# A change to a kernel

A Trainium2 kernel in raw Bass. Each change is traced through the code before it is run; then its result is given, and at the end why.

## The inputs

From the reference program:

~~~python
D_MODEL = 1024
BATCH = 1
SEQ = 512
DEPTH = 2
CHUNK = 64
N_META = 16
N_A_LAYERS = DEPTH // 2
N_B_LAYERS = DEPTH - N_A_LAYERS
D_RNN = 3 * D_MODEL // 2
N_LRU_BLOCKS = 16
LRU_BLOCK = D_RNN // N_LRU_BLOCKS
LRU_C = 8.0
CONV_A_WIDTH = 4
N_FOX_HEADS = 16
FOX_HEAD_DIM = D_MODEL // N_FOX_HEADS
Q_BLOCK = 128
D_FF = ((8 * D_MODEL // 3 + 255) // 256) * 256
CONV_F_WIDTH = 3
DN_ALPHA = (2 * DEPTH) ** 0.25
DN_BETA = (8 * DEPTH) ** -0.25
LN_EPS = 1e-5
HEAD_DIM = 64
NORM_EPS = 1e-6
D_FF_2 = 2752
A_HEADS = 6
A_WIDTH = 384
A_DECAY_LORA = 32
A_AAA_LORA = 32
A_GATE_LORA = 64
A_MV_LORA = 16
A_GN_EPS = 64e-5
A_SLAB = (384, 384, 384, 32, 32, 64)
A_IN = 1280
B_HEADS = 6
B_WIDTH = 384
B_KV_LATENT = 128
B_IDX_HEADS = 8
B_IDX_DIM = 64
B_TOPK_MAX = 256
B_QUERY_BLOCK = 128
B_SLAB = (384, 128, 512, 64, 8)
B_IN = 1096
C_HEADS = 4
C_WIDTH = 256
C_CHUNK = 128
C_ROPE_BASE = 10000.0
C_SLAB = (256, 256, 256, 256)
C_IN = 1024
D_MIX = 1024
N_IN = 3400
def setup_inputs(seed=0):
    out = dict(first_inputs(seed))
    for name, value in second_inputs(seed + 1).items():
        if name != "x":
            out[name + "_2"] = value
    return out
def setup_inputs(seed=0):
    import zlib
    import numpy as np
    out = dict(_drawn_inputs(seed))
    spreads = {}
    factors = {'a_b_r': 8.0,
     'a_b_i': 8.0,
     'f_conv_b': 3.07,
     'ffn1_norm_2': 3.091,
     'rwkv_w2_2': 2.676,
     'rwkv_a0_2': 2.773,
     'rwkv_k_k_2': 7.607,
     'rwkv_k_a_2': 4.726,
     'rwkv_ln_w_2': 5.591,
     'rwkv_ln_b_2': 8.0,
     'rwkv_vres_mu_2': 11.649,
     'rwkv_v0_2': 17.129,
     'dsa_kv_norm_2': 8.0,
     'ffn2_norm_2': 4.489,
     'final_norm_2': 7.888}
    for name, (base, spread) in spreads.items():
        noise = np.random.default_rng([zlib.crc32(name.encode()), seed]).standard_normal(out[name].shape)
        drawn = base * np.exp(spread * noise) if base else spread * noise
        out[name] = __import__('jax').numpy.asarray(drawn.astype(out[name].dtype))
    for name, factor in factors.items():
        out[name] = (out[name] * factor).astype(out[name].dtype)
    return out
~~~

## The kernel

This version passes the check below. Parts that the changes do not touch are left out, as marked.

~~~python
import concourse.bass as bass
from concourse import mybir
from contextlib import ExitStack, contextmanager
import math
import numpy as np
FP32 = mybir.dt.float32
FP32R = mybir.dt.float32r
ALU = mybir.AluOpType
ACT = mybir.ActivationFunctionType
AX = mybir.AxisListType
P = 128
D = 1024
KT = D // P
# ... lines 14 to 55 left out
def stage(nc, name, *signals):
    sems = {s: nc.alloc_semaphore(f"{name}_{s}") for s in signals}
    with nc.Block() as block:
        yield block, sems
    nc.clear_and_free_semaphores(list(sems.values()))
    nc.all_engine_barrier()
# ... lines 62 to 114 left out
def lru_stage(nc, m, d, following):
    a = m.lru
    G, U = N_RNN // 3, 2 * N_RNN
# ... lines 118 to 128 left out
    with stage(nc, "lru", "loaded0", "loaded1", "loaded2", "loaded3", "mix_loaded", "preloaded", "x_hi", "x_lo", "w_hi", *tokens, "vec_loaded", "const",
               "w_lo", "unit_done", "emptied", "convolved", "r_psum", "i_psum", "r_out", "i_out", "tanh_ready",
# ... lines 131 to 133 left out
        def _(sp):
            def load(u):
                if u >= 4:
                    sp.wait_ge(s["w_lo"], u - 3)
# ... lines 138 to 153 left out
            for slot, source in enumerate(following):
                sp.wait_ge(s["w_lo"], U + slot - 3)
# ... lines 156 to 172 left out
        def _(pe):
            def unit(u):
                pe.wait_ge(s["w_lo"], u + 1)
                if u >= 2:
                    pe.wait_ge(s["emptied"], u - 1)
                for h in range(2):
                    cols = slice(h * HALF, (h + 1) * HALF)
                    for k in range(KT):
# ... lines 181 to 183 left out
                        for n, (left, right) in enumerate(((m.ws.hi, m.xs.hi), (m.ws.hi, m.xs.lo), (m.ws.lo, m.xs.hi))):
# ... lines 185 to 187 left out
            def mix(g):
                pe.wait_ge(s["mix_lo"], g + 1)
                pe.wait_ge(s["c_lo"], 3 * g + 3)
                for j in range(3):
                    uses = [n for n, (k, to) in enumerate(pairs) if to == j]
                    for gate, (out, psum) in enumerate((("r_out", "r_psum"), ("i_out", "i_psum"))):
                        if 3 * g + j:
                            pe.wait_ge(s[out], 3 * g + j)
                        for h in range(2):
                            for n in uses:
                                w = slice((7 * gate + n) * P, (7 * gate + n + 1) * P)
                                t, cols = 3 * g + pairs[n][0], slice(h * HALF, (h + 1) * HALF)
                                for q, (left, right) in enumerate(((a.mix.hi, m.hid.hi), (a.mix.hi, m.hid.lo),
# ... lines 201 to 215 left out
        def _(act):
            def split_hi(u):
                act.wait_ge(s[f"loaded{u % 4}"], 16 * (u // 4) + 16)
                if u >= 3:
                    act.wait_ge(s["unit_done"], u - 2)
                nc.scalar.copy(m.ws.hi[:, u % 3, :], m.raw[:, u % 4, :]).then_inc(s["w_hi"], 1)
            def keep_rec(g, j):
# ... lines 223 to 226 left out
                nc.scalar.copy(S1.sbuf(pads[j][:, 3:3 + T1]), S1.psum(m.ps, 2 * (u % 2))).then_inc(s["emptied"], 1)
# ... lines 228 to 252 left out
            def round_convolved(g, j):
                t = 3 * g + j
                act.wait_ge(s["convolved"], t + 1)
                nc.scalar.copy(m.hid.hi[:, t, :], conv(g, j)).then_inc(s["c_hi"], 1)
            def round_mix(g):
                act.wait_ge(s["mix_loaded"], 16 * g + 16)
                nc.scalar.copy(a.mix.hi[:, :], a.raw[:, :]).then_inc(s["mix_hi"], 1)
            def round_hidden(g, j):
                t = 3 * g + j
                act.wait_ge(s["product"], t + 1)
                nc.scalar.copy(m.hid.hi[:, t, :], conv(g, j)).then_inc(s["hid_hi"], 1)
            split_hi(0)
            for k in range(KT):
                act.wait_ge(s[tokens[k]], 16)
                nc.scalar.copy(m.xs.hi[:, k, :], m.x[:, k, :]).then_inc(s["x_hi"], 1)
# ... lines 268 to 303 left out
        def _(dve):
            own = Own(dve, s["vec_own"])
            def split_lo(u):
                dve.wait_ge(s["w_hi"], u + 1)
                nc.vector.tensor_tensor(m.ws.lo[:, u % 3, :], m.raw[:, u % 4, :], m.ws.hi[:, u % 3, :].bitcast(FP32),
                                        ALU.subtract).then_inc(s["w_lo"], 1)
# ... lines 310 to 322 left out
            def rest_of_convolved(g, j):
                t = 3 * g + j
                dve.wait_ge(s["c_hi"], t + 1)
                nc.vector.tensor_tensor(m.hid.lo[:, t, :], conv(g, j), m.hid.hi[:, t, :].bitcast(FP32),
                                        ALU.subtract).then_inc(s["c_lo"], 1)
            def rest_of_mix(g):
                dve.wait_ge(s["mix_hi"], g + 1)
                nc.vector.tensor_tensor(a.mix.lo[:, :], a.raw[:, :], a.mix.hi[:, :].bitcast(FP32), ALU.subtract).then_inc(
# ... lines 331 to 350 left out
            def rest_of_hidden(g, j):
                t = 3 * g + j
                dve.wait_ge(s["hid_hi"], t + 1)
                nc.vector.tensor_tensor(m.hid.lo[:, t, :], conv(g, j), m.hid.hi[:, t, :].bitcast(FP32),
                                        ALU.subtract).then_inc(s["hid_lo"], 1)
            split_lo(0)
            for k in range(KT):
                dve.wait_ge(s["x_hi"], k + 1)
                nc.vector.tensor_tensor(m.xs.lo[:, k, :], m.x[:, k, :], m.xs.hi[:, k, :].bitcast(FP32),
                                        ALU.subtract).then_inc(s["x_lo"], 1)
# ... lines 361 to 418 left out
class Split:
    def __init__(self, hi, lo):
        self.hi, self.lo = hi, lo
class Rms:
# ... lines 423 to 430 left out
    def half_lo(self, dve, h, k):
        dve.wait_ge(self.s["x_hi"], KT * h + k + 1)
        self.nc.vector.scalar_tensor_tensor(self.m.xs.lo[:, k, self.half[h]], self.x(k)[:, self.half[h]],
                                            self.m.col(self.gain, k), self.m.xs.hi[:, k, self.half[h]].bitcast(FP32),
                                            ALU.mult, ALU.subtract).then_inc(self.s["x_lo"], 1)
    def split_hi(self, act, k):
        self.nc.scalar.activation(self.m.xs.hi[:, k, :], self.x(k), ACT.Copy, scale=self.m.col(self.gain, k)).then_inc(
            self.s["x_hi"], 1)
    def split_lo(self, dve, k):
        dve.wait_ge(self.s["x_hi"], self.split + k + 1)
        self.nc.vector.scalar_tensor_tensor(self.m.xs.lo[:, k, :], self.x(k), self.m.col(self.gain, k),
                                            self.m.xs.hi[:, k, :].bitcast(FP32), ALU.mult, ALU.subtract).then_inc(
            self.s["x_lo"], 1)
# ... lines 444 to 466 left out
class Stream:
    SIGNALS = ("loaded0", "loaded1", "loaded2", "loaded3", "w_hi", "w_lo", "unit_done")
    RAW, SLOTS = 4, 3
    def __init__(self, nc, m, s, units, homes=None):
        self.nc, self.m, self.s, self.units = nc, m, s, units
        self.n_hi = self.n_lo = 0
        self.homes = homes or {}
        self.ring = [u for u in range(len(units)) if u not in self.homes]
        self.turn = {u: n for n, u in enumerate(self.ring)}
    def place(self, u):
        w = slice(0, self.cols(u))
        if u in self.homes:
            return [half[:, w] for half in self.homes[u][:2]]
        return [half[:, self.turn[u] % self.SLOTS, w] for half in (self.m.ws.hi, self.m.ws.lo)]
    def freed(self, u):
        if u in self.homes:
            return self.homes[u][2]
# ... lines 484 to 487 left out
    def load_all(self, sp, preloaded=0, ahead_of=None, other=None):
        for u in range(preloaded):
            sp.sem_inc(self.s[f"loaded{u}"], 16)
        for u in range(preloaded, len(self.units)):
            if u >= self.RAW:
                sp.wait_ge(self.s["w_lo"], u - self.RAW + 1)
            if u == ahead_of:
                other()
            sp.dma_start(self.m.raw[:, u % self.RAW, 0:self.cols(u)], self.units[u]).then_inc(
                self.s[f"loaded{u % self.RAW}"], 16)
    def split_hi(self, act, upto):
        while self.n_hi < min(upto, len(self.units)):
            u = self.n_hi
            act.wait_ge(self.s[f"loaded{u % self.RAW}"], 16 * (u // self.RAW) + 16)
            if self.freed(u):
                act.wait_ge(self.s["unit_done"], self.freed(u))
            self.nc.scalar.copy(self.place(u)[0], self.m.raw[:, u % self.RAW, 0:self.cols(u)]).then_inc(self.s["w_hi"], 1)
            self.n_hi += 1
    def split_lo(self, dve, upto):
        while self.n_lo < min(upto, len(self.units)):
            u = self.n_lo
            hi, lo = self.place(u)
            dve.wait_ge(self.s["w_hi"], u + 1)
            self.nc.vector.tensor_tensor(lo, self.m.raw[:, u % self.RAW, 0:self.cols(u)], hi.bitcast(FP32),
                                         ALU.subtract).then_inc(self.s["w_lo"], 1)
            self.n_lo += 1
    def multiply(self, pe, u, bank, x, k0, start, stop, ready=None, tiles=None, both_halves=None):
        pe.wait_ge(self.s["w_lo"], u + 1)
        (hi, lo), n = self.place(u), self.cols(u) // P
        tiles = tiles or (0, n)
        for k in range(*tiles):
# ... lines 519 to 522 left out
            for q, (a, b) in enumerate(terms):
# ... lines 524 to 528 left out
class LayerNorm:
    SIGNALS = ("sum_psum", "sq_psum", "mean_ready", "mean_square", "var_ready", "std_ready", "rstd_ready", "centred",
# ... lines 531 to 554 left out
    def moments(self, dve, h):
# ... lines 556 to 561 left out
        self.nc.vector.scalar_tensor_tensor(self.squared[:, self.cols[h]], self.m.ps[:, 6 + h, 0:S1.width], 1.0 / D,
                                            self.rstd[:, self.cols[h]], ALU.mult, ALU.subtract).then_inc(
# ... lines 564 to 573 left out
    def scale(self, dve, h, k):
        x = self.x(h, k)
        self.nc.vector.tensor_tensor(x, x, self.mean[:, self.cols[h]], ALU.subtract).then_inc(self.s["centred"], 1)
        dve.wait_ge(self.s["centred"], self.scaled + KT * h + k + 1)
# ... lines 578 to 587 left out
    def rest(self, dve, h, k):
        if self.split:
            dve.wait_ge(self.s["x_ready"], self.tiles + KT * h + k + 1)
            self.nc.vector.tensor_tensor(self.xs.lo[:, k, self.cols[h]], self.x(h, k),
                                         self.xs.hi[:, k, self.cols[h]].bitcast(FP32), ALU.subtract).then_inc(self.s["x_lo"], 1)
# ... lines 593 to 619 left out
def part_two_memory(nc, m):
    def place(name, shape, at, dtype=FP32):
        return nc.alloc_sbuf_tensor_at(f"two_{name}", shape, dtype, offset=at)
    KB = 1024
    base = nc.sbuf_base
    behind = m.raw_at + 16 * KB
    rows = place("rows", [P, 4, SEQ], base + 16 * KB)
    m.xs = Split(place("x_hi", [P, KT, SEQ], base, FP32R), place("x_lo", [P, KT, SEQ], behind, FP32R))
    m.ws = Split(*[place(f"w_{n}", [P, 3, KT * P], behind + (16 + i * 12) * KB, FP32R) for i, n in enumerate(("hi", "lo"))])
    m.mid = [rows[:, j, :] for j in range(2)]
    m.acc, m.rstd = rows[:, 2, :], rows[:, 3, :]
    hidden = behind + 40 * KB
    m.spare = Split(*[place(f"spare_{n}", [P, KT * P], hidden + (44 + 16 + 4 * i) * KB, FP32R) for i, n in enumerate(("hi", "lo"))])
    m.hs = Split(*[place(f"h_{n}", [P, FT2, SEQ], hidden + i * 44 * KB, FP32R) for i, n in enumerate(("hi", "lo"))])
    m.low = place("low", [P, 10 * SEQ], hidden)
    m.other = place("other", [P, 16, SEQ], hidden + 20 * KB)
    misc = place("misc", [P, 4 * SEQ], hidden + 52 * KB)
    m.ret_v = misc[:, 0:2 * SEQ].rearrange("p (n f) -> p n f", f=256)
    m.values = [misc[:, (2 + f) * SEQ:(3 + f) * SEQ] for f in range(2)]
    m.reset = misc[:, 2 * SEQ:3 * SEQ]
# ... lines 640 to 645 stand in the diff
class Part:
    def __init__(self, kind, layer, gain, units, before):
        self.kind, self.layer, self.gain, self.units = kind, layer, gain, units
        self.u = before.u + len(before.units) if before else 0
        self.p = before.p + (before.kind != "mix_out") if before else 0
        self.h = before.h + FT2 * (before.kind == "ffn") if before else 0
        self.o = before.o + KT * (before.kind in ("ffn", "mix_out")) if before else 0
        self.first = before is None
def chain_parts(d, what):
    parts = []
    for kind, l, f in what:
        gain, units = {"ffn": lambda: (f"ffn{f}_norm{l}", swiglu_units(d[f"swi{f}_in"][l], d[f"swi{f}_out"][l])),
                       "mix_in": lambda: (f"mix_norm{l}", mix_units(d["mix_in"][l])),
                       "mix_out": lambda: (None, [d["mix_out"][l][t] for t in range(KT)]),
                       "final": lambda: ("final_norm", [])}[kind]()
        parts.append(Part(kind, l, gain, units, parts[-1] if parts else None))
    return parts
def chain_stage(nc, m, d, name, what, carried=False):
    x = lambda k: m.x[:, k, META:T1]
    parts = chain_parts(d, what)
    units = [u for part in parts for u in part.units]
    NO, NV, NR, GATE, TURN, INDEX = 15, 2, 10, 13, 17, 8
    REST = FT2 - 1
    N = NO + NV + NR
    rwkv = m.low.rearrange("p (n t) -> p n t", t=SEQ)
    pads = [m.work[:, j, 0:SEQ + 1] for j in range(4)]
    diff = [m.work[:, 4 + j, 0:SEQ] for j in range(4)]
    swapped = [m.wide[:, j * SEQ:(j + 1) * SEQ] for j in range(4)]
    cos, sin = m.keys[:, 0:SEQ], m.keys[:, SEQ:2 * SEQ]
    with stage(nc, name, *Stream.SIGNALS, *Rms.SIGNALS, "y_hi", "y_lo", "scaled", "silu_ready", "product", "hidden",
# ... lines 676 to 682 stand in the diff
        follows = [norm[i + 1] if i + 1 < len(parts) else None for i in range(len(parts))]
        @block.sync
        def _(sp):
            def turn_constants():
                sp.dma_start(m.keys[:, 0:2 * SEQ], d["ret_turn"]).then_inc(s["turn_loaded"], 16)
# ... lines 688 to 699 stand in the diff
                    sp.dma_start(d["out"][:, k, :], x(k)).then_inc(s["stored"], 16)
                sp.wait_ge(s["stored"], 16 * KT)
        @block.tensor
        def _(pe):
            def first_units(part, rms, banks):
                ready = (s["x_lo"], rms.split)
                if part.first:
                    st.multiply(pe, part.u, banks[0], m.xs, 0, True, True, ready)
                    st.multiply(pe, part.u + 1, banks[1], m.xs, 0, True, True)
                    rms.total(pe)
                    return
# ... lines 711 to 715 left out
            def halves(rms):
                def piece(u, h, k):
                    (hi, lo), w = st.place(u), slice(k * P, (k + 1) * P)
                    for q, (a, b) in enumerate(((hi, m.xs.hi), (hi, m.xs.lo), (lo, m.xs.hi))):
# ... lines 720 to 727 left out
                for u in range(1, 4):
                    pe.wait_ge(s["w_lo"], u + 1)
# ... lines 730 to 748 left out
            for part, rms in zip(parts, norm):
                if part.kind == "ffn":
                    if carried and part.first:
# ... lines 752 to 754 left out
                    for t in range(3 if carried and part.first else 1, FT2):
# ... lines 756 to 760 left out
                    for t in range(KT):
                        bank = out_bank(part, t)
                        for n, (a, b) in enumerate(THIRDS):
# ... lines 764 to 766 left out
                elif part.kind == "mix_out":
# ... lines 768 to 786 left out
        def _(act):
# ... lines 788 to 792 left out
            if carried:
                act.sem_inc(s["w_hi"], 1)
                st.n_hi = 1
# ... lines 796 to 807 left out
                ln.root(act, 1)
                tile(0, 4)
                st.split_hi(act, 4)
                for k in range(5, KT):
                    tile(0, k)
                st.split_hi(act, 5)
                for k in range(KT):
                    tile(1, k)
                for k in range(KT):
                    norm[0].square(act, k)
                    if k == 4:
# ... lines 819 to 827 stand in the diff
                    if k == 4:
                        st.split_hi(act, 1)
                    norm[0].split_hi(act, k)
                st.split_hi(act, 2)
                for k in range(KT):
                    norm[0].square(act, k)
                    if k == 3:
                        st.split_hi(act, 3)
            for part, rms, following in zip(parts, norm, follows):
                u = part.u
                if part.kind == "mix_out":
# ... lines 839 to 844 left out
                if part.kind == "ffn":
                    st.split_hi(act, u + 4)
                    for t in range(FT2):
# ... lines 848 to 852 left out
                        act.wait_ge(s["hidden"], part.h + t + 1)
                        nc.scalar.copy(m.hs.hi[rows, t, :], mid[rows, :]).then_inc(s["hidden_hi"], 1)
# ... lines 855 to 859 left out
                elif part.kind == "mix_in":
                    for v in range(N):
                        st.split_hi(act, u + v + 4)
                        if v == INDEX + 3:
                            act.wait_ge(s["emptied"], INDEX + 1)
                            act.wait_ge(s["own"], 5)
                            nc.scalar.copy(m.other[HD:P, INDEX, :], m.other[0:HD, INDEX, :]).then_inc(s["index_moved"], 1)
                            nc.scalar.copy(m.other[0:HD, NO, :], m.other[HD:P, NO, :]).then_inc(s["index_moved"], 1)
# ... lines 868 to 871 left out
                        if TURN <= v < TURN + 4:
                            i = v - TURN
                            act.wait_ge(s["emptied"], 9 + i + 1)
                            for q in range(4):
                                ins = nc.scalar.copy(swapped[i][32 * q:32 * q + 32, :],
# ... lines 877 to 879 left out
        def _(dve):
# ... lines 881 to 888 left out
            if carried:
                dve.sem_inc(s["w_lo"], 1)
                st.n_lo = 1
# ... lines 892 to 912 left out
                norm[0].half_lo(dve, 0, KT - 1)
                for k in range(KT):
                    ln.scale(dve, 1, k)
                    if k:
                        norm[0].half_lo(dve, 1, k - 1)
                    if k == 4:
                        st.split_lo(dve, 5)
                norm[0].half_lo(dve, 1, KT - 1)
                for k in range(KT):
                    norm[0].add(dve, k)
                    if k == 4:
# ... lines 924 to 932 stand in the diff
            else:
                for k in range(KT):
                    if k == 4:
                        st.split_lo(dve, 1)
                    norm[0].split_lo(dve, k)
                st.split_lo(dve, 2)
                for k in range(KT):
                    norm[0].add(dve, k)
                    if k == 3:
                        st.split_lo(dve, 3)
            for part, rms, following in zip(parts, norm, follows):
                u = part.u
                if part.kind == "mix_out":
# ... lines 946 to 953 left out
                if part.kind == "ffn":
                    st.split_lo(dve, u + 4)
                    for t in range(FT2):
# ... lines 957 to 970 left out
                        nc.vector.tensor_tensor(mid[rows, :], mid[rows, :], m.rstd[rows, :], ALU.mult).then_inc(
                            s["hidden"], 1)
# ... lines 973 to 975 left out
                        nc.vector.tensor_tensor(rest, mid[rows, :], m.hs.hi[rows, t, :].bitcast(FP32),
                                                ALU.subtract).then_inc(s["hidden_lo"], 1)
# ... lines 978 to 984 left out
                elif part.kind == "mix_in":
# ... lines 986 to 988 left out
                    for v in range(N):
# ... lines 990 to 1015 left out
                        if r >= 0:
                            pad = pads[r % 4]
                            dve.wait_ge(s["emptied"], v + 1)
                            own.then(nc.vector.tensor_tensor(diff[r % 4], pad[:, 0:SEQ], pad[:, 1:1 + SEQ], ALU.subtract))
                            own.wait()
                            nc.vector.scalar_tensor_tensor(rwkv[:, r, :], diff[r % 4], m.col(f"rwkv_mu{part.layer}", r),
# ... lines 1022 to 1028 left out
def attention_stage(nc, m, d, following):
# ... lines 1030 to 1034 left out
    APART = (9,)
    late_bank = lambda n: 7 if n in APART else 0
    place = lambda n: (m.early.hi, m.early.lo) if n == 0 else (m.ws.hi[:, (n - 1) % 3, :], m.ws.lo[:, (n - 1) % 3, :])
# ... lines 1038 to 1066 left out
    hidden = lambda t, hh: m.convs[:, 2 * (t % 2) + hh, :]
    soft, low, c = [at.forget[0:HEADS1, k, :] for k in range(3)]
    forget_bias = m.col("kv_f_b", 0, HEADS1)
    with stage(nc, "attend", "loaded0", "loaded1", "loaded2", "loaded3", "bias0", "bias1", "c_stored",
               "preloaded", "hidden", "shown", *[Carried.PREFIX + n for n in Carried.SIGNALS], "w_hi", "w_lo", "forget_psum",
# ... lines 1072 to 1077 left out
        def _(sp):
            def load(n):
                if n > 4:
                    sp.wait_ge(s_["w_lo"], n - 4)
# ... lines 1082 to 1090 left out
            for n in range(4):
                sp.sem_inc(s_[f"loaded{n}"], 16)
# ... lines 1093 to 1104 left out
            for slot, source in enumerate(following):
                sp.wait_ge(s_["w_lo"], 4 * PAIRS + slot - 4)
# ... lines 1107 to 1109 left out
        def _(pe):
            def forget(h, k):
                w = slice(k * HEADS1, (k + 1) * HEADS1)
                for q, (a, b) in enumerate(((m.forget_w.hi, m.xs.hi), (m.forget_w.hi, m.xs.lo), (m.forget_w.lo, m.xs.hi))):
# ... lines 1114 to 1116 left out
            def piece(unit, h, k, bank):
                (hi, lo), w = place(unit), slice(k * P, (k + 1) * P)
                for q, (a, b) in enumerate(((hi, m.xs.hi), (hi, m.xs.lo), (lo, m.xs.hi))):
# ... lines 1120 to 1123 left out
            def first_pair():
# ... lines 1125 to 1130 left out
                for q in range(1, 4):
                    pe.wait_ge(s_["w_lo"], q)
# ... lines 1133 to 1145 left out
            def chunk(n):
                pe.wait_ge(s_["w_lo"], n // 2)
# ... lines 1148 to 1259 left out
        def _(pool):
            blocks = lambda ap: ap[:, META:T1].rearrange("p (n f) -> p n f", f=QB)
            def hide(t):
# ... lines 1263 to 1265 left out
                for hh in range(2):
                    plain = at.bias[:, 2 * (t % 2) + hh, :]
                    nc.gpsimd.tensor_copy(hidden(t, hh)[:, 0:META], plain[:, 0:META]).then_inc(s_["hidden"], 1)
                    nc.gpsimd.tensor_tensor(blocks(hidden(t, hh)), blocks(plain),
                                            m.causal[:, :].unsqueeze(1).broadcast_to([P, NQ, QB]), ALU.add).then_inc(
                        s_["hidden"], 1)
            def show(s):
                t, i = s // NQ, s % NQ
                for hh in range(2):
                    pool.wait_ge(s_["masked"], 2 * s + hh + 1)
                    if i == 0 and hh == 0:
                        pool.wait_ge(s_["hidden"], 4 * t + 4)
                    nc.gpsimd.tensor_copy(hidden(t, hh)[:, queries(i)], at.bias[:, 2 * (t % 2) + hh, queries(i)]).then_inc(
# ... lines 1279 to 1286 left out
        def _(act):
            def split_hi(n):
                act.wait_ge(s_[f"loaded{n % 4}"], 16 * (n // 4) + 16)
                if n >= 4:
                    act.wait_ge(s_["chunk_psum"], n + 2 if n < 7 else 2 * (n - 2))
                nc.scalar.copy(place(n)[0], m.raw[:, n % 4, :]).then_inc(s_["w_hi"], 1)
            def empty(n):
# ... lines 1294 to 1298 left out
                nc.scalar.copy(dst[:, halves[h]], m.ps[:, bank, 0:HALF]).then_inc(s_["chunk_out"], 1)
# ... lines 1300 to 1315 left out
            def keep_turned(s, hh):
# ... lines 1317 to 1319 left out
                ins = nc.scalar.copy(at.probT[:, hh, 0:full], m.ps[:, turned_bank(use), 0:full])
                if i < LAST:
                    rest = slice(full, full + QB + (META if i == 0 else 0))
                    ins = nc.scalar.copy(at.probT[0:META, hh, rest], m.ps[0:META, turned_bank(use), rest])
                ins.then_inc(s_["turn_out"], 1)
            def keep_values(t):
                use, j = value_turns(t), t % 2
                if t < PAIRS:
                    act.wait_ge(s_["turned"], use + 1)
                    nc.scalar.copy(v[j][:, 0:4, :], m.ps[:, turned_bank(use), :].rearrange("p (n f) -> p n f", f=P)).then_inc(
# ... lines 1330 to 1332 left out
                if t:
                    ins = nc.scalar.copy(at.rest[0:META, :, :], m.ps[0:META, turned_bank(use), P:3 * P].rearrange(
                        "p (n f) -> p n f", f=P))
                if t < PAIRS:
                    ins = nc.scalar.copy(v[j][0:META, 4, :], m.ps[0:META, turned_bank(use), 0:P])
                ins.then_inc(s_["turn_out"], 1)
            def round_out(t):
                act.wait_ge(s_["out_done"], NQ * (t + 1))
                nc.scalar.copy(m.outs.hi[:, t, :], at.attended[:, t % 2, :]).then_inc(s_["out_hi"], 1)
# ... lines 1342 to 1398 left out
        def _(dve):
            def split_lo(n):
                hi, lo = place(n)
                dve.wait_ge(s_["w_hi"], n)
                nc.vector.tensor_tensor(lo, m.raw[:, n % 4, :], hi.bitcast(FP32), ALU.subtract).then_inc(s_["w_lo"], 1)
            def stabilise(s):
# ... lines 1405 to 1408 left out
                for hh in range(2):
                    dve.wait_ge(s_["scored"], 2 * s + hh + 1)
                    if i == 0:
                        dve.wait_ge(s_["hidden"], 4 * t + 2 * hh + 2)
                    else:
                        dve.wait_ge(s_["shown"], 2 * (LAST * t + i - 1) + hh + 1)
                    nc.vector.tensor_tensor_reduce(out=logits(s, hh)[:, 0:nk], in0=scores[hh][:, 0:nk], in1=hidden(t, hh)[:, 0:nk],
# ... lines 1416 to 1456 left out
            def rest_of_out(t):
                dve.wait_ge(s_["out_hi"], t + 1)
                nc.vector.tensor_tensor(m.outs.lo[:, t, :], at.attended[:, t % 2, :], m.outs.hi[:, t, :].bitcast(FP32),
                                        ALU.subtract).then_inc(s_["out_lo"], 1)
# ... lines 1461 to 1493 left out
            own.then(nc.vector.tensor_tensor(low, low, soft, ALU.subtract))
# ... lines 1495 to 1517 left out
def part_one_memory(nc, m):
    at = -(-nc.sbuf_base // 32) * 32
    def place(name, shape, dtype=FP32, where=None):
        nonlocal at
        t = nc.alloc_sbuf_tensor_at(f"one_{name}", shape, dtype, offset=at if where is None else where)
        if where is None:
            at += -(-math.prod(shape[1:]) // 8) * 32
        return t
    row = T1 * 4
    m.xs = Split(place("x_hi", [P, KT, T1], FP32R), place("x_lo", [P, KT, T1], FP32R))
    m.raw_at = at
    m.raw = place("raw", [P, 4, KT * P])
    m.ws = Split(place("w_hi", [P, 3, KT * P], FP32R), place("w_lo", [P, 3, KT * P], FP32R))
    hi = at
    m.hs = Split(place("h_hi", [P, FT, T1], FP32R), place("h_lo", [P, FT, T1], FP32R))
    lo = hi + FT * row
# ... lines 1534 to 1537 left out
    m.hid = Split(place("hid_hi", [P, N_RNN, T1], FP32R, hi), place("hid_lo", [P, N_RNN, T1], FP32R, lo))
# ... lines 1539 to 1543 left out
    a.mix = Split(place("lru_mix_hi", [P, 14 * P], FP32R, work + 14 * P * 4), place("lru_mix_lo", [P, 14 * P], FP32R, work))
# ... lines 1545 to 1547 left out
    for l, (rows, units, width) in enumerate(((N_RNN, 2 * KEPT_TILES[0], 6 * P), (KT, KEPT_TILES[1], KT * P))):
# ... lines 1549 to 1551 left out
        m.kept_for.append((Split(*kept), Split(*gate)))
    m.early = Split(*[place(f"early_{n}", [P, KT * P], FP32R, work + i * 4 * KT * P) for i, n in enumerate(("hi", "lo"))])
    forget = work + 4 * 4 * (T1 + 4) + 2 * row
    m.forget_raw = place("forget_raw", [P, KT * HEADS1], FP32, forget)
    m.forget_w = Split(*[place(f"forget_w_{n}", [P, KT * HEADS1], FP32R, forget + (i + 1) * 4 * KT * HEADS1)
                         for i, n in enumerate(("hi", "lo"))])
    m.outs = Split(place("out_hi", [P, KT, T1], FP32R, hi), place("out_lo", [P, KT, T1], FP32R, lo))
# ... lines 1559 to 1579 left out
def layer_stage(nc, m, d, l, following):
# ... lines 1581 to 1583 left out
    OU = len(out_units)
    U2 = OU + IN
    hidden = m.hid if l == 0 else m.outs
    spans = ((0, 6), (6, 12)) if l == 0 else ((0, 8),)
    G = len(spans)
    APART = (KEPT_TILES[l], 1)
# ... lines 1590 to 1596 left out
    ahead = (((4, 5), (6, 7), (8, 9), (11, 13), (15, 16)), ((3, 4), (5, 6), (7, 8), (9, 10)))[l]
# ... lines 1598 to 1605 left out
    with stage(nc, f"layer{l}", *Stream.SIGNALS, *LayerNorm.SIGNALS, "preloaded", "half_done", "out_ready", "summed", "square",
               "squares_summed", "own", "warm", "early_loaded", "early_hi", "early_lo", "forget_loaded", "evacuated", "emptied", "convolved", "pads_free", "gelu", "product", "hidden_hi",
               "hidden_lo") as (block, s):
        homes = {OU - G * APART[0] + n: (m.kept.hi[:, n, :], m.kept.lo[:, n, :], 0) for n in range(G * APART[0])}
        homes[EXTRA] = (m.kept_gate.hi, m.kept_gate.lo, OU - G * (APART[0] - 1) if l == 0 else 0)
        st = Stream(nc, m, s, units, homes)
# ... lines 1612 to 1617 left out
        def _(sp):
            st.load_all(sp, 4)
# ... lines 1620 to 1622 left out
            for slot, source in enumerate(following):
                sp.wait_ge(s["w_lo"], len(units) - 3 + slot)
# ... lines 1625 to 1627 left out
        def _(pe):
            def product(u, h, bank, src, k0, k, start, stop):
                hi, lo = st.place(u)
                w = slice(k * P, (k + 1) * P)
                for q, (a, b) in enumerate(((hi, src.hi), (hi, src.lo), (lo, src.hi))):
# ... lines 1633 to 1635 left out
            def multiply(u, bank, src, k0, start, stop, halves=(0, 1), tiles=None):
                pe.wait_ge(s["w_lo"], u + 1)
# ... lines 1638 to 1642 left out
            def output(p, u, src, parts):
# ... lines 1644 to 1647 left out
                for t in range(first_apart[p]):
                    to = bank(t, 0)
                    for n, (a, b) in enumerate(parts):
                        if p and t == 0:
                            pe.wait_ge(s["hidden_lo"], b)
                        multiply(u + len(parts) * t + n, to, src, a, n == 0, n == len(parts) - 1).then_inc(s["unit_done"], 1)
                for t in apart[p]:
                    to = bank(t, 0)
                    for n, (a, b) in enumerate(parts):
                        ins = multiply(u + len(parts) * t + n, to, src, a, n == 0, n == len(parts) - 1, (0,))
                    ins.then_inc(s["half_done"], 1)
                for t in apart[p]:
                    to = bank(t, 1)
                    for n, (a, b) in enumerate(parts):
                        multiply(u + len(parts) * t + n, to, src, a, n == 0, n == len(parts) - 1, (1,)).then_inc(
# ... lines 1663 to 1665 left out
            output(0, 0, hidden, spans)
            for h in range(2):
                for k in range(KT):
                    pe.wait_ge(s["x_lo"], KT * h + k + 1)
                    for u in range(4 - h):
                        if h == 0 and k == 0:
                            pe.wait_ge(s["w_lo"], OU + u + 1)
# ... lines 1673 to 1685 left out
        def _(act):
# ... lines 1687 to 1694 left out
            for t in range(first_apart[0]):
                st.split_hi(act, ahead[t][0])
                square(0, t)
                st.split_hi(act, ahead[t][1])
            nc.scalar.activation(m.stat[:, 0:1], m.eps[:, 0:1], ACT.Sqrt).then_inc(s["warm"], 1)
            for n, t in enumerate(apart[0]):
# ... lines 1701 to 1715 left out
            for t in range(FT):
# ... lines 1717 to 1722 left out
                nc.scalar.copy(S1.sbuf(pads[j][0][:, 2:2 + T1]), S1.psum(m.ps, 4 * j)).then_inc(s["evacuated"], 1)
                nc.scalar.copy(S1.sbuf(pads[j][1][:, 2:2 + T1]), S1.psum(m.ps, 4 * j + 2)).then_inc(s["emptied"], 1)
# ... lines 1725 to 1728 left out
                nc.scalar.copy(m.hs.hi[:, t, :], convs[j][1]).then_inc(s["hidden_hi"], 1)
# ... lines 1730 to 1735 left out
            nc.scalar.copy(m.early.hi[:, :], m.raw[:, 0, :]).then_inc(s["early_hi"], 1)
            if l == 0:
                act.wait_ge(s["forget_loaded"], 16)
                nc.scalar.copy(m.forget_w.hi[:, :], m.forget_raw[:, :]).then_inc(s["early_hi"], 1)
# ... lines 1740 to 1744 left out
        def _(dve):
# ... lines 1746 to 1776 left out
            for t in range(first_apart[0]):
                st.split_lo(dve, ahead[t][0])
                empty(0, t)
                st.split_lo(dve, ahead[t][1])
            for n, t in enumerate(apart[0]):
# ... lines 1782 to 1798 left out
            for t in range(FT):
# ... lines 1800 to 1819 left out
                nc.vector.tensor_tensor(m.hs.lo[:, t, :], convs[j][1], m.hs.hi[:, t, :].bitcast(FP32),
                                        ALU.subtract).then_inc(s["hidden_lo"], 1)
# ... lines 1822 to 1827 left out
            nc.vector.tensor_tensor(m.early.lo[:, :], m.raw[:, 0, :], m.early.hi[:, :].bitcast(FP32), ALU.subtract).then_inc(
                s["early_lo"], 1)
            if l == 0:
                dve.wait_ge(s["early_hi"], 2)
                nc.vector.tensor_tensor(m.forget_w.lo[:, :], m.forget_raw[:, :], m.forget_w.hi[:, :].bitcast(FP32),
                                        ALU.subtract).then_inc(s["early_lo"], 1)
# ... lines 1834 to 1882 left out
        self.lo = low[:, 3 * N:3 * N + SEQ]
# ... lines 1884 to 1905 left out
def rwkv_prepare_stage(nc, m, layer, d):
    w, ix = Rwkv(m), Dsa(m)
    C, LW, IH = 3, layer == 1, 8
# ... lines 1909 to 1913 left out
    place = lambda u: 4 + u if u < FIRST else 6 + heads[u][1] % 2
    NT = SEQ // P
    inverse = w.norm
    col = lambda n, c: m.col(f"rwkv_{n}{layer}", c)
    with stage(nc, f"rwkv_prep{layer}", "loaded", "lo_ready", "mv_ready", "z_psum", "z_out", "cum_ready", "exp_out", "sq_ready",
               "ss_psum", "ss_ready", "root_ready", "spread", "prod_ready", "bonus_psum", "bonus_out", "v_saved", "own",
               "scaled", "lo_opened", "iw_psum", "iw_ready", "rel_psum", "rel_out", "hidden", "added") as (block, s):
        @block.sync
        def _(sp):
            sp.dma_start(w.lo_w, d["rwkv_lo"][layer]).then_inc(s["loaded"], 16)
            sp.wait_ge(s["loaded"], 16)
        @block.tensor
        def _(pe):
# ... lines 1927 to 1934 left out
            def low_ranks(c):
                if c:
                    pe.wait_ge(s["z_out"], c)
                for q, (lo, n) in enumerate(((0, 32), (32, 32), (64, 64))):
# ... lines 1939 to 1990 left out
        def _(act):
# ... lines 1992 to 2002 left out
            for c in range(C):
# ... lines 2004 to 2008 left out
                nc.scalar.copy(w.g[:, c, :], m.ps[:, 2, :]).then_inc(s["z_out"], 1)
# ... lines 2010 to 2022 left out
        def _(pool):
            if not LW:
                nc.gpsimd.tensor_copy(m.v_first[:, :, :], w.v).then_inc(s["v_saved"], 1)
            for i, b in enumerate(blocks):
                score = ix.score[b]
                nc.gpsimd.memset(score, 0.0).then_inc(s["hidden"], 1)
                pool.wait_ge(s["hidden"], 2 * i + 1)
                diag = score[:, b * QB:(b + 1) * QB]
                nc.gpsimd.affine_select(out=diag, in_=diag, compare_op=ALU.is_ge, fill=HIDDEN, base=0,
                                        pattern=[[-1, QB]], channel_multiplier=1).then_inc(s["hidden"], 1)
        @block.vector
        def _(dve):
            own = Own(dve, s["own"])
            def add(u):
# ... lines 2037 to 2042 left out
                else:
                    dve.wait_ge(s["hidden"], 2 * i + 2)
# ... lines 2045 to 2048 left out
            if LW:
# ... lines 2050 to 2053 left out
                own.then(nc.vector.tensor_tensor(w.mv[32:48, :], w.mv_pad[32:48, 0:SEQ], src, ALU.subtract))
# ... lines 2055 to 2070 left out
            for c in range(C):
# ... lines 2072 to 2075 left out
                if LW:
                    sv = w.neg[:, c, :]
                    own.then(nc.vector.tensor_tensor(w.prod[c], m.v_first[:, c, :], v, ALU.subtract))
# ... lines 2079 to 2118 left out
def rwkv_recurrence_stage(nc, m, layer):
# ... lines 2120 to 2143 left out
    with stage(nc, f"rwkv_rec{layer}", "v_turned", "b_turned", "k_turned", "a_turned", "tok_v", "tok_b", "tok_k", "tok_a",
# ... lines 2145 to 2170 left out
        def _(pe):
# ... lines 2172 to 2267 left out
            def by_chunk(dst, *terms):
                for h, c in blocks:
                    for n, (left, right) in enumerate(terms):
# ... lines 2271 to 2346 left out
        def _(act):
            def take(dst, src, made, out, t):
                act.wait_ge(s[made], t + 1)
                nc.scalar.copy(dst, src).then_inc(s[out], 1)
# ... lines 2351 to 2469 left out
class Late:
    def __init__(self, m):
# ... lines 2472 to 2481 left out
        self.centred = [slot(ring, c) for c in range(3)]
# ... lines 2483 to 2485 left out
        self.st = [slot(ring, 13), slot(ring, 14), slot(ring, 15), slot(m.wide, 5)]
# ... lines 2487 to 2489 left out
def mixers_end_stage(nc, m, layer, d):
# ... lines 2491 to 2494 left out
    col = lambda n, c: m.col(f"rwkv_{n}{layer}", c)
# ... lines 2496 to 2500 left out
    ret = [(2 * pair + hh, j) for pair in range(2) for j in range(NK) for hh in range(2)]
    NA, NR = len(dsa), len(ret)
    R0 = 6
    stream = [("ret", r) for r in range(R0)]
    for g in range(NR - R0):
        stream += [("dsa", g), ("ret", R0 + g)]
    stream += [("dsa", a) for a in range(NR - R0, NA)]
    N, SB, LB = len(stream), 3, 4
    bank = lambda i: (0, 1, 6)[i % SB]
    peak, shift, total = ([m.stat[:, LB * i + j:LB * i + j + 1] for j in range(LB)] for i in range(3))
# ... lines 2511 to 2517 stand in the diff
               "weighed", "y_ready", "y_squared", "y_sums", "y_root", "y_factor", "y_spread", "y_normed", "final_psum",
               "done") as (block, s):
        @block.sync
# ... lines 2521 to 2527 stand in the diff
            def sums(dst, src):
                for n in range(NT):
                    last = nc.tensor.matmul(dst[:, 2 * n:2 * n + 2], src[:, n * P:(n + 1) * P], m.head_ones[:, 0:P:HD],
                                            start=True, stop=True)
                return last
            def spread(dst, factor):
                for n in range(NT):
                    for h in range(2):
                        last = nc.tensor.matmul(dst[half(h), n * P:(n + 1) * P],
                                                factor[:, 2 * n + h:2 * n + h + 1].broadcast_to([P, HD]), m.ident[:, :],
                                                start=True, stop=True)
                return last
            def latent_query(h):
                if h < 2:
                    pe.wait_ge(s["centred"], h + 1)
# ... lines 2543 to 2594 left out
            for c in range(C):
                nc.tensor.matmul(m.ps[:, 2 + c, :], m.head_ones, w.v[:, c, :], start=True, stop=True).then_inc(
                    s["mean_psum"], 1)
# ... lines 2598 to 2604 left out
            pe.wait_ge(s["w_loaded"], 16)
# ... lines 2606 to 2610 left out
            for c in range(C):
                pe.wait_ge(s["f_squared"], c + 1)
                last = sums(m.ps[:, 5, 4 + 2 * NT * c:4 + 2 * NT * (c + 1)], e.squares[c])
            last.then_inc(s["f_sums"], 1)
            pe.wait_ge(s["c_factor"], 1)
            pe.wait_ge(s["centred"], C)
# ... lines 2617 to 2629 left out
            pe.wait_ge(s["f_root"], 1)
# ... lines 2631 to 2640 left out
            for i, (kind, u) in enumerate(stream):
# ... lines 2642 to 2676 left out
        def _(act):
# ... lines 2678 to 2685 left out
            def keep_retained(i):
                act.wait_ge(s["weighed"], (i + 1) * NR // 2)
                nc.scalar.copy(e.yf[i], m.ps[:, 7, :]).then_inc(s["y_ready"], 1)
# ... lines 2689 to 2692 left out
            nc.scalar.activation(c_lat, c_lat, ACT.Copy, scale=m.col(f"dsa_kv_norm{layer}")).then_inc(s["c_gained"], 1)
            for c in range(C):
                act.wait_ge(s["centred"], c + 1)
                nc.scalar.activation(e.squares[c], e.centred[c], ACT.Square).then_inc(s["f_squared"], 1)
# ... lines 2697 to 2701 left out
            act.wait_ge(s["f_sums"], 1)
            nc.scalar.activation(e.factor, m.ps[:, 5, 4:4 + 2 * NT * C], ACT.Sqrt, scale=1.0 / HD, bias=m.eps[:, 2:3]).then_inc(
                s["f_root"], 1)
            for h in range(2, H):
                latent_query(h)
            act.wait_ge(s["c_psum"], 1)
            nc.scalar.copy(e.c_tok, m.ps[:, 5, :].rearrange("p (n f) -> p n f", f=P)).then_inc(s["tok_ready"], 1)
            exponentiate(0)
            for u, (b, h) in enumerate(dsa):
                if u + 1 < NA:
                    exponentiate(u + 1)
                act.wait_ge(s["probT_psum"], u + 1)
                if u >= 2:
# ... lines 2715 to 2720 stand in the diff
                    keep_retained(1)
                elif u == RET_SUMS:
                    act.wait_ge(s["y_sums"], 1)
                    nc.scalar.activation(e.y_factor, m.ps[:, 7, 0:4 * NT], ACT.Sqrt, scale=1.0 / HD,
                                         bias=m.eps[:, 1:2]).then_inc(s["y_root"], 1)
            act.wait_ge(s["final_psum"], 2)
            nc.scalar.copy(m.y[:, 4, 0:SEQ], m.ps[:, 0, :]).then_inc(s["done"], 1)
        @block.vector
        def _(dve):
            own = Own(dve, s["own"])
            def evict(i):
# ... lines 2732 to 2757 left out
            def to_rwkv_out(c):
                y = e.centred[c]
# ... lines 2760 to 2769 left out
            for c in range(C):
                dve.wait_ge(s["mean_psum"], c + 1)
                nc.vector.scalar_tensor_tensor(e.centred[c], m.ps[:, 2 + c, :], -1.0 / HD, w.v[:, c, :], ALU.mult,
                                               ALU.add).then_inc(s["centred"], 1)
            dve.wait_ge(s["const_loaded"], 16)
# ... lines 2775 to 2782 left out
            dve.wait_ge(s["f_root"], 1)
            nc.vector.reciprocal(e.factor, e.factor).then_inc(s["f_factor"], 1)
            evict(3)
            for c in range(C):
                dve.wait_ge(s["spread"], c + 1)
                nc.vector.tensor_tensor(e.centred[c], e.centred[c], m.ps[:, 2 + c, :], ALU.mult).then_inc(s["normed"], 1)
# ... lines 2789 to 2791 left out
            for i, (kind, u) in enumerate(stream):
                if i < R0:
                    continue
                if i + 1 < N:
                    evict(i + 1)
                if kind == "ret":
                    negate(i + 1)
                    continue
                dve.wait_ge(s["exp_done"], u + 1)
                own.then(nc.vector.reciprocal(total[u % LB], total[u % LB]))
                negate(i + 1)
                own.wait()
                x = e.logits[u % LB][:, 0:(dsa[u][0] + 1) * QB]
# ... lines 2805 to 2810 stand in the diff
                    dve.wait_ge(s["y_root"], 1)
                    nc.vector.reciprocal(e.y_factor, e.y_factor).then_inc(s["y_factor"], 1)
                elif u == RET_FIRST:
                    to_retained_out(0)
                elif u == RET_SECOND:
                    to_retained_out(1)
                elif u == NA - 1:
                    dve.wait_ge(s["final_psum"], 1)
                    nc.vector.tensor_copy(m.y[:, 3, 0:SEQ], m.ps[:, 7, :]).then_inc(s["done"], 1)
            keep(NA - 2)
# ... lines 2821 to 2823 left out
def part_two(nc, m, d):
# ... lines 2825 to 2827 left out
    chain_stage(nc, m, d, "chain1", [("mix_out", 0, 0), ("ffn", 0, 2), ("ffn", 1, 1), ("mix_in", 1, 0)])
    mixers(nc, m, 1, d)
    chain_stage(nc, m, d, "chain2", [("mix_out", 1, 0), ("ffn", 1, 2), ("final", 0, 0)])
def mixers(nc, m, layer, d):
    rwkv_prepare_stage(nc, m, layer, d)
    rwkv_recurrence_stage(nc, m, layer)
    mixers_end_stage(nc, m, layer, d)
# ... lines 2835 to 2866 left out
def layout(a):
# ... lines 2868 to 2900 left out
    for l in range(2):
# ... lines 2902 to 2917 left out
        lo = np.zeros((P, 768), w.dtype)
# ... lines 2919 to 2923 left out
        A[f"mix_out{l}"] = weight_tiles(a["w_out_2"][l], P)
# ... lines 2925 to 2966 left out
~~~

## The check

Each version is built for the chip and then run in the instruction-level simulator with its race detector on. The run must end, and the outputs must be finite and agree with the reference within bounds. A version can fail by a data race, a semaphore race, a deadlock, NaN or inf, wrong values, a read of memory that it has not written, or a refusal by the build. The simulator fills memory that was never written with NaN and refuses most reads of bytes that still belong to an earlier tile. The race detector takes semaphore waits and drains, with what follows from them, as order. Queue order serves between TensorE's matmuls and transposes, except in the row-tile case below; on another engine it does not order a compute instruction's write after an earlier compute instruction's read, whatever the distance. It also counts as data races, when nothing orders them, two engines on one PSUM bank and 32-partition quadrant, reads included; two matmuls from different row tiles of one tiling mode into one bank and quadrant; and two Pool instructions in which different Q7 cores both read or both write the same 16 partitions, the cores being counted from each operand's start partition. A wait on an engine's compute instruction covers its earlier compute instructions. Most reads of SBUF or PSUM bytes last written under another tensor's name are refused, padding included.

## Change 1, to the kernel above

~~~diff
--- before.py
+++ after.py
@@ -640,6 +640,8 @@
     m.work = place("work", [P, 8, 532], hidden + 60 * KB)
     m.wide = place("wide", [P, 8 * SEQ], hidden + 60 * KB + 8 * 532 * 4)
     m.keys = place("keys", [P, 9 * QB + 40], hidden + 60 * KB + 8 * 532 * 4 + 16 * KB)
+    m.ahead = Split(*[place(f"ahead_{n}", [P, KT * P], hidden + (20 + 8 + 4 * i) * KB, FP32R) for i, n in enumerate(("hi", "lo"))])
+    m.ahead_raw = place("ahead_raw", [P, KT * P], hidden + 60 * KB + 4 * 532 * 4)
     m.y = place("y", [P, KT, T1], base)
     m.high = place("high", [P, 14 * SEQ + 384], base + KT * T1 * 4)
     m.ring = place("ring", [P, 2, 4 * KT * P], base + KT * T1 * 4 + (14 * SEQ + 384) * 4)
@@ -676,7 +678,7 @@
                "hidden_hi", "hidden_lo", "out_ready", "emptied", "shifted", "own", "v_psum", "v_ready", "gated", "turn_loaded", "moved",
                "turned", "final_ready", "stored", "index_moved", "masks_loaded",
                *([Carried.PREFIX + n for n in Carried.SIGNALS] if carried else ())) as (block, s):
-        homes = {0: (m.early.hi, m.early.lo, 0), 4: (m.spare.hi, m.spare.lo, 0)} if carried else None
+        homes = {0: (m.early.hi, m.early.lo, 0), 4: (m.spare.hi, m.spare.lo, 0)} if carried else {0: (m.ahead.hi, m.ahead.lo, 0)}
         st = Stream(nc, m, s, units, homes)
         norm = [Rms(nc, m, s, x, part.gain, part.p, KT if carried and part.p else 0) for part in parts]
         ln = Carried(nc, m, s, 1, False) if carried else None
@@ -688,12 +690,12 @@
             if parts[-1].kind == "mix_in":
                 if carried:
                     sp.dma_start(m.masks[:, :], d["masks"]).then_inc(s["masks_loaded"], 16)
-                st.load_all(sp, 4 if carried else 0, parts[-1].u, turn_constants)
+                st.load_all(sp, 4 if carried else 1, parts[-1].u, turn_constants)
                 sp.wait_ge(s["turn_loaded"], 16)
                 if carried:
                     sp.wait_ge(s["masks_loaded"], 16)
             else:
-                st.load_all(sp)
+                st.load_all(sp, 1)
             if parts[-1].kind == "final":
                 for k in range(KT):
                     sp.wait_ge(s["final_ready"], k + 1)
@@ -819,9 +821,9 @@
                         st.split_hi(act, 6)
                 st.split_hi(act, 7)
             elif parts[0].kind == "mix_out":
+                act.sem_inc(s["w_hi"], 1)
+                st.n_hi = 1
                 for k in range(KT):
-                    if k == 4:
-                        st.split_hi(act, 1)
                     nc.scalar.copy(m.hs.hi[:, k, :], m.y[:, k, 0:SEQ]).then_inc(s["y_hi"], 1)
             else:
                 for k in range(KT):
@@ -924,9 +926,9 @@
                         st.split_lo(dve, 6)
                 st.split_lo(dve, 7)
             elif parts[0].kind == "mix_out":
+                dve.sem_inc(s["w_lo"], 1)
+                st.n_lo = 1
                 for k in range(KT):
-                    if k == 4:
-                        st.split_lo(dve, 1)
                     dve.wait_ge(s["y_hi"], k + 1)
                     nc.vector.tensor_tensor(m.hs.lo[:, k, :], m.y[:, k, 0:SEQ], m.hs.hi[:, k, :].bitcast(FP32),
                                             ALU.subtract).then_inc(s["y_lo"], 1)
@@ -2511,7 +2513,8 @@
     HALF_RET, ALL_RET = NR // 2 - R0, NR - R0
     RET_SUMS, RET_FIRST, RET_SECOND = ALL_RET + 1, ALL_RET + 3, ALL_RET + 5
     RWKV_OUT = (4, 6, 8)
-    with stage(nc, f"mixers_end{layer}", "w_loaded", "const_loaded", "mean_psum", "centred", "f_squared", "f_sums", "f_root",
+    AHEAD = 9
+    with stage(nc, f"mixers_end{layer}", "w_loaded", "const_loaded", "ahead_loaded", "ahead_hi", "ahead_lo", "mean_psum", "centred", "f_squared", "f_sums", "f_root",
                "f_factor", "spread", "normed", "c_squared", "c_gained", "c_sums", "c_root", "c_factor", "c_spread", "c_ready",
                "c_psum", "tok_ready", "q_psum", "q_out", "scored", "evicted",
                "shift_ready", "exp_done", "own", "prob_ready", "probT_psum", "probT_ready", "out_psum", "out_ready",
@@ -2521,7 +2524,9 @@
         def _(sp):
             sp.dma_start(e.both, d["dsa_w"][layer]).then_inc(s["w_loaded"], 16)
             sp.dma_start(e.consts, d["ret_const"]).then_inc(s["const_loaded"], 16)
+            sp.dma_start(m.ahead_raw[:, :], d["mix_out"][layer][0]).then_inc(s["ahead_loaded"], 16)
             sp.wait_ge(s["w_loaded"], 16)
+            sp.wait_ge(s["ahead_loaded"], 16)
             sp.wait_ge(s["const_loaded"], 16)
         @block.tensor
         def _(pe):
@@ -2715,6 +2720,9 @@
                     act.wait_ge(s["out_psum"], u - 1)
                 nc.scalar.copy(e.probT[u % 2][:, 0:(b + 1) * QB], m.ps[:, 2 + u % 2, 0:(b + 1) * QB]).then_inc(
                     s["probT_ready"], 1)
+                if u == AHEAD:
+                    act.wait_ge(s["ahead_loaded"], 16)
+                    nc.scalar.copy(m.ahead.hi[:, :], m.ahead_raw[:, :]).then_inc(s["ahead_hi"], 1)
                 if u == HALF_RET:
                     keep_retained(0)
                 elif u == ALL_RET:
@@ -2805,6 +2813,10 @@
                 nc.vector.tensor_scalar(x, x, total[u % LB], None, ALU.mult).then_inc(s["prob_ready"], 1)
                 if u >= 2:
                     keep(u - 2)
+                if u == AHEAD:
+                    dve.wait_ge(s["ahead_hi"], 1)
+                    nc.vector.tensor_tensor(m.ahead.lo[:, :], m.ahead_raw[:, :], m.ahead.hi[:, :].bitcast(FP32), ALU.subtract).then_inc(
+                        s["ahead_lo"], 1)
                 if u in RWKV_OUT:
                     to_rwkv_out(RWKV_OUT.index(u))
                 elif u == RET_SUMS:
~~~

### Trace

1. The hunks in order.
 - Memory: `ahead` hi/lo at hidden+28 KB and +32 KB, 4 KB each, inside the bytes of `other`. `ahead_raw` at hidden+60 KB+8512, inside `work`.
 - Chain homes: the non-carried chains get `{0: ahead}`.
 - Loads: `load_all` gets `preloaded=1` in non-carried chains; this touches `loaded0` and `raw` slot 0.
 - ACT and DVE in the mix_out branch: `sem_inc` on `w_hi` and `w_lo`, `n_hi = n_lo = 1`, and the split of unit 0 removed.
 - mixers_end: `AHEAD = 9`, semaphores `ahead_loaded`, `ahead_hi`, `ahead_lo`, one more DMA with its wait on SP.
 - ACT loop at `u == AHEAD`: a wait and a copy, placed after the `probT` copy. DVE loop at `u == AHEAD`: a wait on `ahead_hi` and a subtract, placed after `keep(u - 2)`.

2. Memory. `other` is 16 slots of 2 KB from hidden+20 KB, so `ahead.hi` covers slots 4 and 5 and `ahead.lo` slots 6 and 7. `ahead_raw` spans bytes 8512 to 12608 of `work`, which is row 4 and most of row 5 (2128 bytes each). Do live tensors of mixers_end sit there? Most placements of `Rwkv`, `Dsa` and `Late` are left out, so this stays undecided. In the next chain, `hs.hi` tiles 0 to 7 take hidden+0 to 16 KB and `hs.lo` starts at hidden+44 KB. The mix_out operand copies therefore miss `ahead`. `hs.hi` tiles 14 to 17 do cover it, but they belong to the later ffn part.

3. Chain loading. Is `loaded0` still consistent? SP adds 16 for unit 0. Units 1, 2 and 3 load into raw slots 1 to 3. Unit 4 waits `w_lo >= 1`, then loads slot 0 and brings `loaded0` to 32. ACT waits for unit 4 with `16 * (4 // 4) + 16` = 32, and nobody waits at 16. Unit 8 waits `w_lo >= 5`, which follows unit 4's split. The count closes.

4. Split counts. After `sem_inc`, `w_hi` = 1 and `n_hi` = 1. Unit 1's copy makes it 2, and DVE waits `w_hi >= 2` for unit 1. PE waits `w_lo >= 1` for unit 0, whose data came from the previous stage, behind `nc.all_engine_barrier()`. The ring becomes [1, 2, 3, 4, ...] with turns 0, 1, 2, 3. Unit 4 reuses unit 1's slot, the same distance of three as before, and unit 3 now has a fresh slot. The body of `freed` is partly left out. The ring lines leave no extra demand on `unit_done`.

5. Operands. The ACT copy writes FP32R from an FP32 SBUF source. The DVE subtract reads two SBUF tensors that both start at partition 0. The DMA source `d["mix_out"][layer][0]` is the very unit 0 that `chain_parts` lists. SP waits `ahead_loaded` at 16. Nothing illegal shows.

6. The new waits in mixers_end need the stream written out. `ret` has 2 pairs x NK x 2 entries. NK's own line is left out. With `R0 = 6`, `HALF_RET = NR // 2 - R0` and `RET_SECOND = ALL_RET + 5`, NK = 2 would give a negative `HALF_RET`. NK = 4, which is 512/128, gives NR = 16, `HALF_RET` = 2 and `ALL_RET` = 10. NK = 8 would put `ALL_RET` at 26, past the 24 DSA entries that six heads and four blocks give. So NR = 16 and NR - R0 = 10.
 Stream positions: 0 to 5 are ret 0 to 5. For g = 0 to 9, position 6+2g is dsa g and 7+2g is ret 6+g. From position 26 on come dsa 10, 11, and so forth. So dsa 9 is at 24, ret 15 at 25 and dsa 10 at 26.

7. DVE at the first interleaved trip, i = 6, u = 0: `evict(7)`, wait `exp_done >= 1`, `negate(7)`, then the probability. At i = 7, a ret: `evict(8)`, `negate(8)`, `continue`. Thus the logits and the negated peak of dsa 1 are made one DVE trip after dsa 0's body.
 At i = 24, u = 9: `evict(25)`, `dve.wait_ge(s["exp_done"], 10)`, `negate(25)`, the multiply with `prob_ready`, `keep(7)`, then the new `dve.wait_ge(s["ahead_hi"], 1)`. Only at i = 25 come `evict(26)` and `negate(26)`, which serve dsa 10.

8. ACT at u = 9: `if u + 1 < NA: exponentiate(u + 1)` comes first, so `exponentiate(10)`. Then `act.wait_ge(s["probT_psum"], 10)`, the `probT` copy, and only then the new wait on `ahead_loaded` and the copy that increments `ahead_hi`.
 Question: can `exponentiate(10)` finish while DVE stands in trip 24? Its body is left out. Its input is the logits of dsa 10, evicted from bank(26) by `evict(26)`, and its shift is the negated peak of position 26. The stage has the signals `evicted` and `shift_ready` for this hand-off. `evict` is defined under `@block.vector`, and the loop calls `evict(i + 1)`, so `evict(26)` is issued only in trip 25. No earlier printed line can produce it: `evict(3)` and the startup calls concern the first positions, and trips 6 to 24 call `evict(7)` to `evict(25)`.

9. The cycle. DVE in trip 24 waits for `ahead_hi`. ACT's `ahead_hi` copy stands behind `exponentiate(10)` in ACT's queue, which the Trainium skill describes as strict FIFO for ScalarE. `exponentiate(10)` needs the results of `evict(26)` and `negate(26)`, and both stand behind the `ahead_hi` wait in DVE's queue. Neither side can advance, and no timing changes that.

10. Did the old code have the same cycle? In trip 24 DVE waited for `exp_done >= 10`, given by `exponentiate(9)`, which ACT runs at u = 8 before its own `probT` wait. `keep(7)` needs the output of dsa 7, so ACT's `probT` copy at u = 7, which follows `exponentiate(8)`; position 22 was negated in trip 21. Both lie behind. The old code never made DVE wait for ACT work placed after `exponentiate(u + 1)` in the same u. The new wait does, in the interleaved region where dsa u+1 is two stream positions ahead. For u of 10 and above, dsa u+1 is position i+1, and the DVE trip makes its eviction and negation itself before any such wait. The value 9 is the last one for which it does not.

11. Could `exponentiate(10)` wait for nothing? Then it would read logits not yet written for this entry, and the passing version would already fail. So the dependency is real though its line is left out.

12. Weighing. The risk over the hidden tenants of `other` and `work` is only possible. The cycle between ACT and DVE in mixers_end is certain from the printed loop order and is met in the first mixers pass, layer 0. The chain changes count out correctly. The forecast is a hang at u = 9, with SP already done and PE and both engines waiting.

Verdict before the run: it deadlocks (chance of passing: 6 in 100).

### Result

The version deadlocked.

~~~text
DeadlockException: Deadlock detected!
simulate(): machine quiescent with 8 timeline(s) still parked — deadlock:
  Core 0: DVE waits for ACT, ACT waits for DVE.
  Core 0: DVE is stuck at I-25273 (TensorTensor, kernel.py:2818): mixers_end0_ahead_hi (Sem103) is 0 and must be >= 1. ACT I-25012 (TensorCopy, kernel.py:2725) would add 1, but comes 3 instructions after I-25007, where ACT is stuck.
  Core 0: ACT is stuck at I-25007 (Activation, kernel.py:2690): mixers_end0_shift_ready (Sem126) is 10 and must be >= 11. DVE I-25278 (TensorScalarPtr, kernel.py:2761) would add 1, but comes 4 instructions after I-25273, where DVE is stuck; 13 more instructions would add to it.
  Core 0: PE is stuck at I-24717 (EventSemaphore, just before kernel.py:2575): mixers_end0_prob_ready (Sem129) is 10 and must be >= 11. DVE I-25287 (TensorScalarPtr, kernel.py:2813) would add 1, but comes 10 instructions after I-25273, where DVE is stuck; 13 more instructions would add to it.
  Core 0: PL is stuck at I-25459 (EventSemaphore, just before kernel.py:60): barrier_Pool_Activation_PE_DVE_SP_gather (Sem96) is 1 and must be >= 4. ACT I-25450 (Drain, just after kernel.py:2735) would add 1, but comes 52 instructions after I-25007, where ACT is stuck; 46 more instructions would add to it.
  Core 0: SP is stuck at I-25457 (EventSemaphore): barrier_Pool_Activation_PE_DVE_SP_release (Sem97) is 0 and must be >= 1. PL
~~~

## Trying a fix

Steps 8 and 9 found it: ACT's `shift_ready` is 10, short of 11; DVE's `ahead_hi` is 0, short of 1. PE's `prob_ready` wait for 11 follows. `AHEAD = 9` set it off. `ALL_RET` is the first `u` whose successor is negated in its own trip.

~~~diff
--- before.py
+++ after.py
@@ -2514,5 +2514,5 @@
     RET_SUMS, RET_FIRST, RET_SECOND = ALL_RET + 1, ALL_RET + 3, ALL_RET + 5
     RWKV_OUT = (4, 6, 8)
-    AHEAD = 9
+    AHEAD = ALL_RET
     with stage(nc, f"mixers_end{layer}", "w_loaded", "const_loaded", "ahead_loaded", "ahead_hi", "ahead_lo", "mean_psum", "centred", "f_squared", "f_sums", "f_root",
                "f_factor", "spread", "normed", "c_squared", "c_gained", "c_sums", "c_root", "c_factor", "c_spread", "c_ready",
~~~

At `u == ALL_RET`, DVE's `evict(i + 1)`, `negate(i + 1)` and `prob_ready` increment all serve ACT before DVE waits for `ahead_hi`. ACT then passes `exponentiate(u + 1)`, PE supplies the transpose, and the copy runs ahead of `keep_retained(1)`. The counts stay unchanged. The risk left is a hidden tenant of `ahead` or `ahead_raw`, such as a tensor of `Late`. The index queries likely held slots 4 to 7 of `other` and are likely dead, so that risk is moderate. Chance of passing: 83 in 100.

The patched version passed the check.

The run confirms that a split at `ALL_RET`, 10, closes no cycle; the version was not run on a chip. The patch cures the fault, adds no wait and keeps all of the change; the split only comes one DSA entry later. The forecast guessed at left-out lines for the tenants of `other`. The pass shows no fault from the placements, but does not prove which tensors held slots 4 to 7.

## Why change 1 failed

The deciding rule comes from the code: each in-order queue waits for an increment placed later in the other. Before the change, DVE's waits on ACT in the interleaved region asked only for work whose own needs DVE had already issued. A chip would be harmed too: the Trainium skill makes ScalarE and VectorE strict FIFO, and unsatisfiable semaphore waits hang. A chip was not run.

The trace in hindsight. The verdict before the run was right, and steps 7 to 9 decided it. One sentence of step 10 is false as written: the old code did make DVE wait for ACT work placed after `exponentiate(u + 1)` in the same u, since at `u == RET_SUMS` (11) DVE waits for `y_root`, which ACT raises in its own u = 11 after `exponentiate(12)`. That wait is harmless because it lies past the interleaved region, where DVE calls `evict(i + 1)` and `negate(i + 1)` for dsa 12 before it, so the verdict stands. Steps 6, 8 and 11 rested on left-out lines: NK = 4 was inferred from `HALF_RET` and the DSA count, and the need of `exponentiate(10)` for DVE's negated peak from signal names. The message confirms the need through `shift_ready`. The doubt of step 2, whether `ahead` and `ahead_raw` overlap live bytes of `other` and `work`, is not settled by the deadlock; the patched version keeps those placements, splits one entry later and passes in the simulator, so it shows no such fault there.

To carry over. When a cross-engine wait is added inside software-pipelined loops, list what the producer engine issues before the awaited increment, including its look-ahead such as `exponentiate(u + 1)`, and check that none of it needs a consumer instruction placed behind the new wait. Interleaved streams need this at the exact trip, since the look-ahead entry may lie two positions on.
